# A change to a kernel

A Trainium2 kernel in Tile. Each change is traced through the code before it is run; then its result is given, and at the end why.

## The inputs

From the reference program:

~~~python
D_MODEL = 1024
BATCH = 1
SEQ = 512
DEPTH = 1
PLE_DIM = 256
RMS_EPS = 1e-6
ROPE_THETA = 10000.0
RET_HEADS = 8
RET_DK = D_MODEL // RET_HEADS
RET_DV = 2 * RET_DK
RET_CHUNK = 128
RET_QK_W = RET_HEADS * RET_DK
RET_V_W = RET_HEADS * RET_DV
NSA_HEADS = 16
NSA_GROUPS = 2
NSA_HPG = NSA_HEADS // NSA_GROUPS
NSA_DH = 64
NSA_Q_W = NSA_HEADS * NSA_DH
NSA_KV_W = NSA_GROUPS * NSA_DH
NSA_GATE_W = 3 * NSA_HEADS
CMP_LEN = 32
CMP_STRIDE = 16
CMP_HIDDEN = 256
SEL_BLOCK = 64
SEL_TOPN = 8
WINDOW = 512
NSA_QBLOCK = 64
FORCE_SCORE = 1e6
NEG_INF = -1e30
MLP_HIDDEN = 4 * D_MODEL
IN_SPLITS = [RET_QK_W, RET_QK_W, RET_V_W, RET_V_W, NSA_Q_W] + [NSA_KV_W] * 6 + [NSA_GATE_W]
D_IN = sum(IN_SPLITS)
kernel_name = "hybrid_retention_nsa_gated_block"
_drawn_inputs = setup_inputs
def setup_inputs(seed: int = 0) -> dict:
    key = jax.random.key(seed)
    ks = jax.random.split(key, 24)
    nrm = lambda k, shape, fan_in: jax.random.normal(k, shape, jnp.float32) * (fan_in ** -0.5)
    gain = lambda k, shape: 1.0 + 0.02 * jax.random.normal(k, shape, jnp.float32)
    L = DEPTH
    offs = jax.random.randint(ks[2], (BATCH, 1), 0, 1024, dtype=jnp.int32)
    return {
        "x": jax.random.normal(ks[0], (BATCH, SEQ, D_MODEL), jnp.float32),
        "p": jax.random.normal(ks[1], (DEPTH, BATCH, SEQ, PLE_DIM), jnp.float32),
        "positions": offs + jnp.arange(SEQ, dtype=jnp.int32)[None, :],
        "norm_mix_g": gain(ks[3], (L, D_MODEL)),
        "w_in": nrm(ks[4], (L, D_MODEL, D_IN), D_MODEL),
        "ret_gn_g": gain(ks[5], (L, RET_V_W)),
        "w_ret_o": nrm(ks[6], (L, RET_V_W, D_MODEL), RET_V_W),
        "cmp_pe_k": 0.1 * jax.random.normal(ks[7], (L, CMP_LEN, NSA_DH), jnp.float32),
        "cmp_k_w1": nrm(ks[8], (L, CMP_LEN * NSA_DH, CMP_HIDDEN), CMP_LEN * NSA_DH),
        "cmp_k_w2": nrm(ks[9], (L, CMP_HIDDEN, NSA_DH), CMP_HIDDEN),
        "cmp_pe_v": 0.1 * jax.random.normal(ks[10], (L, CMP_LEN, NSA_DH), jnp.float32),
        "cmp_v_w1": nrm(ks[11], (L, CMP_LEN * NSA_DH, CMP_HIDDEN), CMP_LEN * NSA_DH),
        "cmp_v_w2": nrm(ks[12], (L, CMP_HIDDEN, NSA_DH), CMP_HIDDEN),
        "w_nsa_o": nrm(ks[13], (L, NSA_Q_W, D_MODEL), NSA_Q_W),
        "w_merge_gate": nrm(ks[14], (L, D_MODEL, 2 * D_MODEL), D_MODEL),
        "w_out": nrm(ks[15], (L, D_MODEL, D_MODEL), D_MODEL),
        "norm_mlp_g": gain(ks[16], (L, D_MODEL)),
        "w_mlp_up": nrm(ks[17], (L, D_MODEL, MLP_HIDDEN), D_MODEL),
        "w_mlp_down": nrm(ks[18], (L, MLP_HIDDEN, D_MODEL), MLP_HIDDEN),
        "norm_ple_g": gain(ks[19], (L, D_MODEL)),
        "w_ple_gate": nrm(ks[20], (L, D_MODEL, D_MODEL), D_MODEL),
        "w_ple_proj": nrm(ks[21], (L, PLE_DIM, D_MODEL), PLE_DIM),
        "norm_final_g": gain(ks[22], (D_MODEL,)),
    }
def setup_inputs(seed=0):
    import zlib
    import numpy as np
    out = dict(_drawn_inputs(seed))
    spreads = {}
    factors = {'norm_mix_g': 4.362,
     'ret_gn_g': 8.0,
     'cmp_pe_k': 22.559,
     'cmp_pe_v': 30.16,
     'norm_mlp_g': 12.611,
     'norm_ple_g': 200.0,
     'norm_final_g': 22.487,
     'w_ple_gate': 21.688,
     'p': 8.0,
     'w_ple_proj': 8.0}
    for name, (base, spread) in spreads.items():
        noise = np.random.default_rng([zlib.crc32(name.encode()), seed]).standard_normal(out[name].shape)
        drawn = base * np.exp(spread * noise) if base else spread * noise
        out[name] = __import__('jax').numpy.asarray(drawn.astype(out[name].dtype))
    for name, factor in factors.items():
        out[name] = (out[name] * factor).astype(out[name].dtype)
    return out
~~~

## The kernel

This version passes the check below. Parts that the changes do not touch are left out, as marked.

~~~python
from contextlib import ExitStack
import numpy as np
import concourse.bass as bass
import concourse.tile as tile
from concourse import mybir
F32 = mybir.dt.float32
F32R = mybir.dt.float32r
I32 = mybir.dt.int32
AF = mybir.ActivationFunctionType
ALU = mybir.AluOpType
AX = mybir.AxisListType
PSUM = bass.MemoryType.PSUM
P = 128
S = 512
# ... lines 15 to 17 left out
NQ = 4
# ... lines 19 to 31 left out
class Piece:
    def __init__(self, src, n=1024, width=512, keep=None, mark=0):
        self.src, self.n, self.width = src, n, width
        self.keep, self.mark = keep, mark
        self.raw, self.hi, self.lo = None, {}, {}
        self.other = ()
        self.first = None
    def load(self, sp):
        if isinstance(self.src, list):
            for i, x in enumerate(self.src):
                w = self.n // len(self.src)
                sp.dma_start(self.raw[:, i * w : (i + 1) * w], x)
        else:
            sp.dma_start(self.raw, self.src)
    def parts(self, c0=0, c1=None):
        return [(self, i) for i in range(c0 // self.width, -(-(c1 or self.n) // self.width))] if self.width else [(self, 0)]
    def cols(self, c0, c1):
        i = c0 // self.width
        c = slice(c0 - i * self.width, c1 - i * self.width)
        return self.hi[i][:, c], self.lo[i][:, c]
class Item:
    def __init__(self, cost, pe=None, post=None, parts=(), look=None, apart=False, eager=False):
        self.cost, self.pe, self.post, self.parts = cost, pe, post, tuple(parts)
        self.apart = apart
        self.eager = eager
        self.look = (4 - len(self.parts) if self.parts else 0) if look is None else look
def weave(a, b):
    ta, tb = sum(i.cost for i in a) or 1, sum(i.cost for i in b) or 1
# ... lines 60 to 72 left out
        self.take, self.give = tuple(take), tuple(give)
        self.end = None
def arrange(ops, rings):
# ... lines 76 to 78 left out
    slot, out = {}, []
    ops = list(ops)
    while ops:
        best = None
        for i, op in enumerate(ops):
# ... lines 84 to 100 left out
        t, _, i = best
# ... lines 102 to 113 left out
def _layer_kernel(ctx, tc, a, out):
# ... lines 115 to 118 left out
    P_ = {}
    def open_(name, **kw):
        g = tc.tile_pool(name=name, reuse_waits="tile", **kw)
        P_[name] = g.__enter__()
# ... lines 123 to 128 left out
    wp = open_("wp", bufs=2)
    sm = open_("sm", bufs=2)
    dram = open_("dram", bufs=1, space=bass.MemoryType.DRAM)
    psp = open_("psp", bufs=1, space=PSUM)
    def bank(tag, shape=(P, S)):
        return psp.tile(list(shape), F32, tag=tag, name="ps_" + tag, bufs={"s": 2, "t": 2}.get(tag, 1))
# ... lines 135 to 138 left out
    def issue(p):
        if p.keep:
            if p.raw is None:
                p.raw = P_[p.keep].tile([P, p.n], F32, name=f"raw_{p.keep}_{p.mark}")
# ... lines 143 to 146 left out
            p.raw = wp.tile([P, p.n], F32, tag="raw", name="raw", bufs=3)
# ... lines 148 to 150 left out
    def part_tile(p, i, c, tag):
        if p.keep:
            return P_[p.keep].tile([P, c.stop - c.start], F32R, name=f"{tag}_{p.keep}_{p.mark}_{i}")
        if p.first is not None and (p.first + i) % 6 > 3:
            return P_["ew"].tile([P, c.stop - c.start], F32R, tag=tag, name=tag, bufs=2)
        return wp.tile([P, c.stop - c.start], F32R, tag=tag, name=tag, bufs=4)
    def split_part(p, i, low=True, eng=dve):
# ... lines 158 to 166 left out
        if low and i not in p.lo:
            p.lo[i] = part_tile(p, i, c, "lo")
            eng.tensor_tensor(p.lo[i], p.raw[:, c], p.hi[i].bitcast(F32), op=ALU.subtract)
# ... lines 170 to 177 left out
    def run(items):
        for it in items:
            order.extend(it.parts)
        for p, _ in order:
# ... lines 182 to 184 left out
        for it in items:
            for _ in it.parts:
                if not it.apart:
                    split(n, eng=pool if order[n][1] in order[n][0].other else dve)
                n += 1
            if it.pe:
                it.pe()
            for p, _ in it.parts:
                if not p.width and not p.keep:
                    used(p)
            if it.post and it.eager:
                it.post()
            ahead, j = it.look, n
            while ahead and j < len(order) and (order[j][0].raw is not None or order[j][0].keep):
                ahead -= bool(order[j][0].width)
                split(j, ahead > 0, pool if order[j][1] in order[j][0].other else dve)
                j += 1
            if it.pe and it.cost > 0.25:
                for fn in [deferred.pop(0) for _ in range(len(deferred))]:
                    fn()
            if it.post and not it.eager:
                it.post()
    def mm3(ps, sh, sl, mh, ml, first, last, again=False):
        pe.matmul(ps, sh, mh, start=first, stop=False, skip_group_check=again)
        pe.matmul(ps, sh, ml, start=False, stop=False, skip_group_check=again)
        pe.matmul(ps, sl, mh, start=False, stop=last, skip_group_check=again)
    def dense(tag, pieces, xs, post, nsub=2, off=0):
# ... lines 212 to 214 left out
        its, seen = [], set()
        for part in np.array_split(np.arange(nk), nsub):
            mine = [mats[i] for i in part]
            new = []
            for p, c, _ in mine:
# ... lines 220 to 229 left out
            fin = (lambda: post(st["ps"])) if part[-1] == nk - 1 else None
# ... lines 231 to 253 left out
    def parts(pool_, t, tag, name, late=False, **kw):
# ... lines 255 to 257 left out
        low = lambda: dve.tensor_tensor(lo, t, hi.bitcast(F32), op=ALU.subtract)
# ... lines 259 to 263 left out
    T = {"blk": {}}
# ... lines 265 to 274 left out
    for name in ("w_mlp_up", "w_mlp_down"):
        wb[name] = a[name].rearrange("(q i) k (j c) -> i j q k c", i=2, j=2)
        sums[name] = {x: dram.tile([16, P, S], F32, name=f"{x}_{name}") for x in ("s1", "s2", "s3", "s4")}
    def sum_steps(chunks):
        copies, adds = [], {}
        for c, (name, q0) in enumerate(chunks):
            q = slice(q0, q0 + 2)
            w = lambda i, j: wb[name][i, j, q].rearrange("q k c -> k q c")
            t = {x: v[q].rearrange("q k c -> k q c") for x, v in sums[name].items()}
            copies.append([(t["s1"], w(1, 1)), (t["s3"], w(0, 0)), (t["s2"], w(0, 0)), (t["s4"], w(0, 1))])
            for l, level in enumerate(([("s1", w(1, 0)), ("s3", w(1, 0))], [("s2", t["s1"])], [("s4", t["s2"])])):
                adds.setdefault(c + l, []).extend((t[x], src) for x, src in level)
        return [[lambda x=x: act.dma_start(*x) for x in g] for g in copies], [[lambda x=x: pool.dma_start(*x, accum_op=ALU.add, max_dma_last_dim=4 * S) for x in adds[n]] for n in sorted(adds)]
    def token_rstd(accs, tag, where="t"):
        def sums():
            ps = bank(where)
            for t in range(NQ):
                for i, acc in enumerate(accs):
                    pe.matmul(ps[:, 2 * t : 2 * t + 2], T[acc][:, t * P : (t + 1) * P], ones[:, 0:2], start=i == 0, stop=i == len(accs) - 1)
            T["ss"] = ps
        def after():
            v = sm.tile([P, NQ], F32, tag=tag + "v", name="v")
            dve.tensor_scalar(v, T["ss"][:, 0 : 2 * NQ].rearrange("p (t o) -> p t o", o=2)[:, :, 0], 1.0 / D, EPS, op0=ALU.mult, op1=ALU.add)
            T[tag] = rsqrt(v, NQ, tag)
        return Item(0.3, sums, after)
# ... lines 300 to 305 left out
    items = []
    add = items.append
    def tables():
        H = S // 2
        def angles():
            ang, kk, kh = T["tb"] = [*(P_["n1"].tile([P, S], F32, name=f"tb{i}") for i in range(2)), P_["nx"].tile([P, S], F32, tag="nr1", name="tb2")]
            dve.tensor_copy(kk[:, 0:H], T["pos_i"])
            for i, ci in enumerate((C_INVN, C_INVR)):
                dve.tensor_scalar_mul(ang[:, i * H : (i + 1) * H], kk[:, 0:H], cst[:, ci : ci + 1])
            dve.tensor_scalar(kk, ang, float(1.0 / (2 * np.pi)), MAGIC, op0=ALU.mult, op1=ALU.add)
            dve.tensor_scalar_add(kk, kk, -MAGIC)
        def turns_():
# ... lines 318 to 320 left out
            dve.tensor_tensor(kk, kk, kh, op=ALU.subtract)
# ... lines 322 to 329 left out
        def ends(n, name, cs, o):
            ang, kk, _ = T["tb"]
            s_ = slice(n * H, n * H + H)
            r_ = slice(64 * o, 64 * o + 64)
            for i in range(2):
                x_ = slice(64 * i, 64 * i + 64)
                c_ = slice(H * i, H * i + H)
# ... lines 337 to 340 left out
        return [Item(0, None, f) for f in (angles, turns_, lambda: folded(0), lambda: folded(1), *(lambda x=x, o=o: ends(*x, o) for x in ((0, "n", C_SGNN), (1, "r", C_SGNR)) for o in range(2)))]
# ... lines 342 to 345 left out
    w_pp = [Piece(a["w_ple_proj"][i]) for i in range(2)]
    NV = 304
    w_nv = [Piece(a["w_nvg"][:, 3 * c : min(3 * c + 3, KT), :].rearrange("p k n -> p (k n)"), NV * min(3, KT - 3 * c), NV) for c in range(3)]
# ... lines 349 to 394 left out
    for nh in range(2):
        for t in range(NQ):
# ... lines 397 to 416 left out
            if (nh, t) == (0, 3):
                bc = over_partitions("n0", lambda: T["rb"])
                add(token_rstd(("acc", "acc_b"), "n0"))
            elif (nh, t) == (1, 1):
                add(bc)
    def make_h(k):
        if k < KT:
            t = T["ht", k] = P_["a0"].tile([P, S], F32, tag="ht", name="ht", bufs=3)
            dve.scalar_tensor_tensor(t, T["xT"][:, k, :], gains[:, G_MIX + k : G_MIX + k + 1], T["rb"], op0=ALU.mult, op1=ALU.mult)
            act.activation(T["h"][k][0], t, AF.Copy)
        if k:
            dve.tensor_tensor(T["h"][k - 1][1], T["ht", k - 1], T["h"][k - 1][0].bitcast(F32), op=ALU.subtract)
# ... lines 429 to 433 left out
    def rope_nsa(ps, scale=1.0, add=True):
        t1 = P_["nx"].tile([P, S], F32, tag="nr1", name="nr1")
        t2 = P_["nx"].tile([P, S], F32, tag="nr2", name="nr2")
        dve.stream_shuffle(t2, ps, HALF_SHUFFLE)
        dve.scalar_tensor_tensor(t1, ps, scale, T["cos_n"], op0=ALU.mult, op1=ALU.mult)
        dve.scalar_tensor_tensor(t2, t2, scale, T["sin_n"], op0=ALU.mult, op1=ALU.mult)
        if not add:
            return t1, t2
        pool.tensor_tensor(t1, t1, t2, op=ALU.add)
        return t1
    def post_nv():
        vcat = T["vcat"]
        for t in range(NQ):
# ... lines 447 to 450 left out
            dve.tensor_tensor(vcat[:, :, :, t, 64:128], vv, vcat[:, :, :, t, 0:64].bitcast(F32), op=ALU.subtract)
        dve.tensor_scalar(gate, gate, 0.5, 0.5, op0=ALU.mult, op1=ALU.add)
    for k in range(KT):
        add(Item(0, None, lambda k=k: make_h(k + 2) if k + 2 <= KT else None))
# ... lines 455 to 462 left out
    def cmp_start():
        n1 = open_("n1", bufs=1)
        T["dup"] = [n1.tile([P, 2, S], F32, name=f"dup{i}") for i in range(2)]
        T["pes"] = n1.tile([P, 2, 16], F32, name="pes")
        T["w2"] = n1.tile([P, 2, 2, 128], F32, name="w2")
        sp.dma_start(T["pes"], a["cmp_pe"])
        sp.dma_start(T["w2"], a["cmp_w2"])
        T["mask"] = n1.tile([P, 256], F32, tag="gl1", name="mask")
# ... lines 471 to 476 left out
    w_cmp = [[Piece(a["cmp_w1"][i, c], width=0, keep="oret") for c in range(4)] for i in range(2)]
    def load_cmp(i, c):
        p = w_cmp[i][c]
        p.raw = T["o_ret"][:, 2 * c : 2 * c + 2, :].rearrange("p a b -> p (a b)")
        sp.dma_start(p.raw, p.src)
    def blocks(i, groups=(0, 1)):
        if 0 in groups:
            T["blk"][i] = P_["n1"].tile([P, 16, 64], F32, tag="blk", name="blk")
# ... lines 485 to 506 left out
    def post_key(br):
# ... lines 508 to 510 left out
        def take(t1):
            for g in range(2):
# ... lines 513 to 516 left out
                d2 = T["kc2"][g][:, 32:].rearrange("p (b r j) -> p b r j", b=NQ, r=2)[:, :, br, :]
                act.activation(d1[r_], src, AF.Copy)
                act.activation(d1[o_], src, AF.Copy)
                pool.tensor_tensor(d2[r_], src, d1[r_].bitcast(F32), op=ALU.subtract)
                pool.tensor_tensor(d2[o_], src, d1[r_].bitcast(F32), op=ALU.subtract)
        return post
    vc = dense("t", [Piece(a["w_nsa"][1])], hs, post_vc)
    kc = dense("s", [Piece(a["w_nsa"][0])], hs, post_kc)
    ks = dense("d", [Piece(a["w_nsa"][2])], hs, post_key(0))
    kw = dense("v", [Piece(a["w_nsa"][3])], hs, post_key(1))
    def compress(i):
        w1 = w_cmp[i]
        st = {}
        its = []
        for c2 in range(2):
            def go(c2=c2):
                if c2 == 0:
                    st["pc"] = bank("st"[i])
                for c in (2 * c2, 2 * c2 + 1):
                    for j in range(4):
                        jj = 4 * c + j
                        r0 = 64 * (j % 2)
                        pe.matmul(st["pc"][r0 : r0 + 62, 0:256], T["blk"][i][:, jj, 0:62], w1[c].raw[:, j * 256 : (j + 1) * 256], start=jj < 2, stop=jj >= 14)
            def post(c2=c2):
# ... lines 541 to 545 left out
                n1 = P_["n1"]
                pc = st["pcs"] = n1.tile([64, 256], F32, tag="pcs", name="pcs")
                act.activation(pc[0:62], st["pc"][64:126, 0:256], AF.Copy)
                dve.tensor_tensor(pc[0:62], pc[0:62], st["pc"][0:62, 0:256], op=ALU.add)
                pc = pc[0:62]
                sq = st["sq"] = n1.tile([64, 256], F32, tag="gl1", name="gl1")
                act.activation(sq[0:62], pc, AF.Square)
                dve.tensor_scalar(sq[0:62], sq[0:62], 0.044715, 1.0, op0=ALU.mult, op1=ALU.add)
                dve.tensor_tensor(sq[0:62], sq[0:62], pc, op=ALU.mult)
            its.append(Item(1.8, go, post, w1[2 * c2].parts() + w1[2 * c2 + 1].parts(), eager=True))
        def gelu():
            sq = st["sq"]
            gl = st["gl"] = P_["n1"].tile([64, 256], F32, tag="gl2", name="gl2")
# ... lines 559 to 565 left out
        def turned():
            st["ht"] = P_["n1"].tile([P, 2, 64], F32, tag="ht", name="ht")
            dve.tensor_copy(st["ht"][:, :, 0:62], st["pt"][:, :, 0:62])
        its.append(Item(0.3, turn, turned))
        def second():
            p2 = st["p2"] = bank("st"[i], (P, 2, 64))
            ht = st["ht"]
            if i == 0:
                for k in range(2):
                    pe.matmul(p2[:, 0, 0:62], T["w2"][:, 0, k, :], ht[:, k, 0:62], start=k == 0, stop=k == 1)
            else:
                for g in range(2):
                    for k in range(2):
                        pe.matmul(p2[0:31, g, :], ht[:, k, 31 * g : 31 * g + 31], T["w2"][:, 1, k, 0:64], start=k == 0, stop=k == 1)
        def store():
            p2 = st["p2"]
            if i == 0:
                for g in range(2):
# ... lines 584 to 586 left out
                    dve.scalar_tensor_tensor(k2[:, 0:31], p2[:, 0, c], 0.0625, k1[:, 0:31].bitcast(F32), op0=ALU.mult, op1=ALU.subtract)
                    act.activation(k1[:, 31:32], ones[:, 0:1], AF.Copy, scale=0.0)
                    act.activation(k2[:, 31:32], ones[:, 0:1], AF.Copy, scale=0.0)
            else:
# ... lines 591 to 593 left out
                dve.scalar_tensor_tensor(vcmp[0:31, :, 64:128], p2[0:31], 0.5, vcmp[0:31, :, 0:64].bitcast(F32), op0=ALU.mult, op1=ALU.subtract)
# ... lines 595 to 602 left out
    R = [dict() for _ in range(NH)]
    def rope_ret(h, which):
        def post(ps):
            rw = P_["rw"]
            t1 = rw.tile([P, S], F32, tag="t1", name="rope1")
            t2 = rw.tile([P, S], F32, tag="t2", name="rope2")
            cos, sin = T["cos_r"], T["sin_r"]
            dve.tensor_tensor(t1, ps, cos, op=ALU.mult)
            dve.tensor_tensor(t2[0:64], ps[64:128], sin[64:128], op=ALU.mult)
            dve.tensor_tensor(t2[64:128], ps[0:64], sin[0:64], op=ALU.mult)
            dve.tensor_tensor(t1, t1, t2, op=ALU.add)
            R[h][which] = parts(rw, t1, "r" + which, "r" + which, late=True)
        return post
    def head_dense(h):
        its = []
# ... lines 618 to 620 left out
        for e in range(2):
# ... lines 622 to 625 left out
            its += dense("dv"[e], [Piece(a["w_ret_qkg"][h, 2 + e])], hs, post_g)
        wv = [Piece(a["w_ret_v"][h, c]) for c in range(2)]
        def post_v():
# ... lines 629 to 633 left out
            def low():
                for i in range(2):
                    o2 = slice(2 * i, 2 * i + 2)
                    dve.tensor_tensor(vl[:, o2, :], R[h]["pv"][i], vh[:, o2, :].bitcast(F32), op=ALU.subtract)
# ... lines 638 to 651 left out
        its += dense("t", [Piece(a["w_ret_qkg"][h, 0])], hs, rope_ret(h, "q"))
        its += dense("t", [Piece(a["w_ret_qkg"][h, 1])], hs, rope_ret(h, "k"))
        return its
    def head_core(h):
        r = R[h]
        r["in"] = []
        its = []
        def inner(m2):
            def go():
                r["pi"] = [bank("t"), bank("t")]
                for i in range(2):
                    mb = 2 * m2 + i
# ... lines 664 to 666 left out
            def post():
                for i in range(2):
                    mb = 2 * m2 + i
# ... lines 670 to 683 left out
        def post():
# ... lines 685 to 694 left out
            on = r["on"] = P_["rw"].tile([P, NQ, 256], F32, tag="on", name="on")
            def normed():
                for nb in range(NQ):
                    dve.tensor_scalar(on[:, nb, :], po[:, nb, :], mv[:, nb, 0:1], rs[:, nb : nb + 1], op0=ALU.subtract, op1=ALU.mult)
# ... lines 699 to 705 left out
        def gated():
            r["ret"] = []
            for e in range(2):
# ... lines 709 to 714 left out
                defer(lambda lo=lo, hi=hi, t=t: dve.scalar_tensor_tensor(lo, t, 0.5, hi.bitcast(F32), op0=ALU.mult, op1=ALU.subtract))
                r["ret"].append((hi, lo))
        its.append(Item(0.9, turn, gated, eager=h == NH - 1))
        return its
    def ret_out(pr):
        its = []
        for n2 in range(KT // 2):
            p = Piece(a["w_ret_o"][pr, n2])
# ... lines 723 to 732 left out
    def mixed(dense_items, core_items, at=(2, 4, 5, 8)):
        o, core, n = [], dict(zip(at, core_items)), 0
        for it in dense_items:
            o.append(it)
            if it.cost > 2:
# ... lines 738 to 747 left out
    items += [vc[0], tb[0], vc[1], Item(0, lambda: close("a0")), Item(0, ret_start), tb[1], v0[0], tb[2], v0[1], tb[3], v0[2], tb[4], b1[0]]
    items += [v0[3], tb[5], b1[1], Item(0, None, round_consts), kc[0], tb[6], kc[1], tb[7], ks[0], c1[0], ks[1], kw[0], c1[1], kw[1], c1[2], b0[0]]
    items += [sil0, g0[0], b0[1], g0[1], c1[3], g0[2], c0[0], g0[3], c1[4], c0[1], qk0[0], c0[2], qk0[1], c0[3], qk0[2], qk0[3], c0[4]]
    chunks = [(name, 4 * qt + i) for qt in range(NQ) for name in wb for i in (0, 2)]
# ... lines 752 to 756 left out
    def among(its, steps):
        o, n = [], 0
        for i, it in enumerate(its):
            o.append(it)
            while n < len(steps) * (i + 1) // len(its):
                o.append(Item(0, None, steps[n]))
                n += 1
        return o
    for h in range(1, NH):
        its = among(mixed(head_dense(h), head_core(h - 1)), folds_[len(folds_) * (h - 1) // 6 : len(folds_) * h // 6])
        if h == 1:
            its.append(Item(0, lambda: close("n1")))
        items += its
        if h % 2 == 0:
            items += ret_out(h // 2 - 1)
    q_cat = [None] * 4
    def q_rope(quad, pr, ps):
        st = {}
        def turn():
            st["t"], st["t2"] = rope_nsa(ps(), add=False)
        def both():
            pool.tensor_tensor(st["t"], st["t"], st["t2"], op=ALU.add)
# ... lines 779 to 784 left out
        def lo():
            for o in range(2):
# ... lines 787 to 789 left out
                pool.tensor_tensor(qc[o_], st["t"][r_], qc[r_].bitcast(F32), op=ALU.subtract)
        return turn, both, hi, lo
    def q_items(i, tag):
# ... lines 793 to 797 left out
        return dense(tag, [Piece(a["w_nsa"][4 + i])], hs, post)
    add(Item(0, lambda: open_("q", bufs=2)))
    items += mixed(sum((q_items(i, "dvdt"[i]) for i in range(4)), []), head_core(NH - 1), (2, 3, 4, 7))
    add(Item(0, lambda: close("rw")))
    items += ret_out(3)
# ... lines 803 to 811 left out
    class Unit:
        def __init__(self, quad, qt):
            self.quad, self.qt, self.g = quad, qt, quad // 2
            self.qs = slice(qt * P, (qt + 1) * P)
            self.nk = (qt + 1) * P
            self.blocks = [(kb, br) for kb in range(qt + 1) for br in range(2)]
            if qt == 3:
                self.spans, self.base = [(0, 512, 32), (512, 1024, 544)], 0
            else:
                self.spans, self.base = [(224, 512, 0)] + ([(512, 512 + 256 * qt, 288)] if qt else []), 256
            self.t, self.pt = {}, {}
        def begin(self):
# ... lines 824 to 827 left out
            self.pr = aw.tile([P, 4, 2, self.nk], F32, tag=f"pr{self.qt}", name="pr")
            self.s = {}
        def scores(self, j):
            qc = q_cat[self.quad]
            k1, k2 = T["kc1"][self.g], T["kc2"][self.g]
            if j == 0:
                self.begin()
                if self.qt == 3:
                    self.pc = bank("t", (P, 4, 32))
                    for i in range(4):
                        pe.matmul(self.pc[:, i, :], qc[:, i, self.qs], k1[:, 0:32], start=True, stop=False)
                        pe.matmul(self.pc[:, i, :], qc[:, i, self.qs], k2[:, 0:32], start=False, stop=True)
            s = self.s[j] = bank("s", (P, 2 * S))
            dg = self.base + 256 * self.qt
            for lo, hi, kcol in self.spans:
                n = hi - lo
                diag = lo <= dg < hi
                pe.matmul(s[:, lo:hi], qc[:, j, self.qs], k1[:, kcol : kcol + n], start=True, stop=False)
                pe.matmul(s[:, lo:hi], qc[:, j, self.qs], k2[:, kcol : kcol + n], start=False, stop=not diag)
                if diag:
                    pe.matmul(s[:, dg : dg + 256], ident_r, mask_r, start=False, stop=True)
        def seen(self, j):
            return self.s[j][:, self.base : self.base + 256 * (self.qt + 1)].rearrange("p (b r j) -> p r b j", r=2, j=P)
        def maxima(self, j):
            cadd = cst[:, C_CADD + 32 * self.qt : C_CADD + 32 * self.qt + 32]
            dve.tensor_reduce(self.nm[:, j, :], self.seen(j), axis=AX.XY, op=ALU.max, negate=True)
            if self.qt < 3:
                dve.tensor_tensor(self.sc[:, j, :], self.s[j][:, 224:256], cadd, op=ALU.add)
            elif j == 0:
                dve.tensor_tensor(self.sc, self.pc, cadd.unsqueeze(1).broadcast_to([P, 4, 32]), op=ALU.add)
# ... lines 858 to 866 left out
        def cmp_shift(self):
            cm = P_["aw"].tile([P, 4], F32, tag="cm", name="cm", bufs=2)
            dve.tensor_reduce(cm, self.sc, axis=AX.X, op=ALU.max)
            dve.tensor_tensor(self.sc, self.sc, cm.unsqueeze(2).broadcast_to([P, 4, 32]), op=ALU.subtract)
# ... lines 871 to 877 left out
        def gated(self):
            sc, rr = self.sc, self.rr
            gv = gate[:, self.qt, :].rearrange("p (b h) -> p h b", b=3)[:, 4 * self.quad : 4 * self.quad + 4, :]
            pool.tensor_tensor(rr, rr, gv, op=ALU.mult)
            if self.qt == 0:
# ... lines 883 to 894 left out
        def low_c(self):
            dve.tensor_tensor(T["pch"][32:64], self.ptc[0:32], T["pch"][0:32].bitcast(F32), op=ALU.subtract)
# ... lines 897 to 908 left out
        def low(self, i):
            lo = P_["aw"].tile([P, S], F32R, tag="ptl", name="ptl", bufs=2)
            dve.tensor_tensor(lo, self.t[i], self.pt[i][0].bitcast(F32), op=ALU.subtract)
# ... lines 912 to 921 left out
        def take_sum(self):
            of = T["nsa"][self.quad][:, :, self.qs]
# ... lines 924 to 927 left out
        def ops(self, index, q_ready, before):
# ... lines 929 to 933 left out
            qt, nb = self.qt, len(self.blocks)
            cols = sum(hi - lo for lo, hi, _ in self.spans)
            tag = f"pr{qt}"
            s, mx, ex = [], [], []
            for j in range(4):
                first = j == 0
                s.append(op("pe", cols / 1200 + 0.11 + 0.85 * (first and qt == 3), lambda j=j: self.scores(j), q_ready + s[-1:],
                            take=["s"] + [tag] * first + ["t"] * (first and qt == 3)))
                mx.append(op("dve", 0.07 + self.nk / 480 + (0.1 if qt < 3 else 0.2 * first), lambda j=j: self.maxima(j), s[-1:],
                             give=[("t", s[0])] * (first and qt == 3)))
# ... lines 944 to 953 left out
            first, t = last, tc_
# ... lines 955 to 960 left out
            op("dve", 0.67, self.take_sum, [low], give=[("ol", low), ("v", first)])
            return out, s, t
    def fill_ops(p, prio, post):
# ... lines 964 to 968 left out
        raw = op("dma", 3.5, None, take=["raw"])
# ... lines 970 to 974 left out
        for k, it in enumerate(dense("d", [p], hs, lambda ps: st.update(ps=ps), 8)):
            i = k // 4
            last = op("pe", 0.65, it, [los[i], last], take=["d"] * (k == 0), give=[("hi", his[i]), ("lo", los[i])] * (k % 4 == 3))
            if k == 0:
                first = last
        post(op, lambda: st["ps"], last, first)
        return out
    def gate_ret(n, prio):
        o = lambda: T["o_ret"][:, n, :]
        def post(op, ps, last, first):
            th = op("act", 0.48, lambda: act.activation(ps(), ps(), AF.Tanh, scale=0.5), [last])
            op("dve", 0.66, lambda: dve.scalar_tensor_tensor(o(), ps(), 1.0, o(), op0=ALU.add, op1=ALU.mult), [th], give=[("d", first)])
        return fill_ops(Piece(a["w_merge_gate"][n]), prio, post)
    th = {}
    def gate_nsa(n, prio):
# ... lines 990 to 992 left out
        def post(op, ps, last, first):
            op("act", 0.48, lambda: tanh(ps), [last], give=[("d", first)])
        return fill_ops(Piece(a["w_merge_gate"][8 + n]), prio, post)
    q_done = {0: [], 1: [], 2: [], 3: []}
    q_taken = {}
    def q_fill(i, prio):
        quad, pr = i // 2, i % 2
        def post(op, ps, last, first):
            rope, both, hi, lo = q_rope(quad, pr, ps)
            r = op("dve", 2.0, rope, [last], take=["nr"], give=[("d", first)])
# ... lines 1003 to 1007 left out
        return fill_ops(Piece(a["w_nsa"][4 + i]), prio, post)
    units = [Unit(quad, qt) for quad in range(4) for qt in (0, 3, 2, 1)]
    fill = [gate_ret(n, at) for n, at in enumerate((6.5, 18, 7.5, 18, 11, 1.5, 15.5, 1))]
    fill += [gate_nsa(n, at) for n, at in enumerate((15, 10, -2))]
    fill += [q_fill(4 + n, at) for n, at in enumerate((-1.5, 4.5, 4.5, 8.5))]
    for quad in (0, 1):
        q_taken[quad] = Op("dma", 0.0, None, take=["q"])
    ops = [q_taken[0], q_taken[1]] + sum(fill, [])
    scored, turned = {}, None
    for i, u in enumerate(units):
# ... lines 1018 to 1020 left out
    for quad, s_ in scored.items():
        ops.append(Op("dma", 0.0, None, s_, give=[("q", q_taken[quad])]))
    rings = {"s": 2, "t": 2, "v": 1, "d": 1, "pth": 2, "ptl": 2, "pch": 1, "ol": 1, "raw": 3, "hi": 4, "lo": 4, "nr": 1, "q": 2}
    rings.update({f"pr{qt}": 1 for qt in range(NQ)})
    ops = arrange(ops, rings)
    copies2 = sum(copies2, [])
    every = len(ops) // (len(copies2) + 2)
    for i, op in enumerate(ops):
# ... lines 1029 to 1038 left out
    adds2 = sum(adds2, [])
    merge_at = len(items)
# ... lines 1041 to 1056 left out
    def gate_items(n):
# ... lines 1058 to 1060 left out
        return dense(next_bank(), [Piece(a["w_merge_gate"][8 + n])], hs, post)
    def merge_items(n):
        def post_m(ps):
# ... lines 1064 to 1069 left out
            dve.scalar_tensor_tensor(lo, t, 0.5, hi.bitcast(F32), op0=ALU.mult, op1=ALU.subtract)
            ms.append((hi, lo))
        return dense(next_bank(), [Piece(a["w_nsa_o"][n])], (lambda: T["nsa_p"], KT), post_m)
    for q, it in enumerate(gate_items(3) + gate_items(3 + 1)):
        items += [it, Item(0, None, lambda q=q: nsa_parts(q))]
    for n in range(KT):
        items += merge_items(n)
        if n + 3 + 2 < KT:
            items += gate_items(n + 3 + 2)
    def out_start():
# ... lines 1080 to 1089 left out
        open_("ew", bufs=2, side="right")
    add(Item(0, out_start))
    SEVEN = ("x00", "x10", "x11", "t1", "t2", "t3", "t4")
    def seventh(x, k, of="gt"):
# ... lines 1094 to 1097 left out
    def taken(x, k, v, sign=1.0, of="gt"):
        hi, lo = seventh(x, k, of)
        act.activation(hi, v, AF.Copy, scale=sign)
        if sign == 1.0:
            defer(lambda: dve.tensor_tensor(lo, v, hi.bitcast(F32), op=ALU.subtract))
        else:
            defer(lambda: dve.scalar_tensor_tensor(lo, v, sign, hi.bitcast(F32), op0=ALU.mult, op1=ALU.subtract))
    def combined(n, g):
        x = T["x1"][n]
        H = S // 2
        k = n % 4
        if n < 4:
            t = T["gf32"][k] = P_["gp"].tile([P, S], F32, name=f"gf{k}")
            act.activation(t, x, AF.Copy, scale=gains[:, g + n : g + n + 1])
            taken("x00", k, t[:, :H])
            def differ():
                d = T["gd", k] = P_["gp"].tile([P, H], F32, name=f"gd{k}")
                dve.tensor_tensor(d, t[:, :H], t[:, H:], op=ALU.subtract)
                taken("t1", k, d)
            differ()
            return
        t = P_["ew"].tile([P, S], F32, tag="t1", name="gf")
        act.activation(t, x, AF.Copy, scale=gains[:, g + n : g + n + 1])
        t0, d = T["gf32"][k], T["gd", k]
        taken("x10", k, t[:, :H])
        taken("x11", k, t[:, H:])
        pool.tensor_tensor(d, d, t[:, H:], op=ALU.add)
        pool.tensor_tensor(t0[:, H:], t[:, H:], t0[:, H:], op=ALU.subtract)
        pool.tensor_tensor(t0[:, :H], d, t[:, :H], op=ALU.subtract)
        def rest():
            taken("t2", k, d, -1.0)
            taken("t3", k, t0[:, H:])
            taken("t4", k, t0[:, :H])
        defer(rest)
    def gained(n, g, acc, mlp=False):
        x = T["x1"][n]
        if mlp:
            combined(n, g)
        else:
            hi, lo = T["gx"][n]
            gc = gains[:, g + n : g + n + 1]
            act.activation(hi, x, AF.Copy, scale=gc)
            defer(lambda: dve.scalar_tensor_tensor(lo, x, gc, hi.bitcast(F32), op0=ALU.mult, op1=ALU.subtract))
        if n == 0:
            T[acc] = P_["ew"].tile([P, S], F32, tag="acc" if mlp else "acc2", name="acc", bufs=2 if mlp else 1)
            act.activation(T[acc], x, AF.Square)
        else:
            sq = P_["ew"].tile([P, S], F32, tag="sq" if mlp else "sq2", name="sq", bufs=2)
            act.activation(sq, x, AF.Square)
            dve.tensor_tensor(T[acc], T[acc], sq, op=ALU.add)
    for n in range(KT):
        def load_x(n=n):
            T["xs", n] = P_["ew"].tile([P, S], F32, tag="xs", name="xs")
            sp.dma_start(T["xs", n], a["xT"][:, n, :])
        def post_x(ps, n=n):
            dve.tensor_tensor(T["x1"][n], ps, T["xs", n], op=ALU.add)
            defer(lambda: gained(n, G_MLP, "acc1", True))
        add(Item(0, load_x))
        items += dense(next_bank(), [Piece(a["w_out"][n])], (lambda: ms, KT), post_x)
    H = S // 2
    class Pair:
        def __init__(self, name, q):
            self.q = q
            w, t = wb[name], sums[name]
            self.w = {"m1": w[0, 0, q], "m2": w[0, 1, q], "p4": w[1, 1, q], "p5": t["s1"][q], "p6": t["s2"][q], "p7": t["s3"][q], "p3": t["s4"][q]}
        def product(self, name, piece, col):
            ps_, x, first = {"p5": ("b", "t1", True), "m1": ("a", "x00", True), "m2": ("c", "x10", True), "p6": ("a", "t2", False), "p3": ("b", "x11", False),
                             "p7": ("a", "t3", False), "p4": ("a", "t4", False)}[name]
            def go():
                if first:
                    tag = {"a": "dv"[self.q % 2], "b": "t", "c": "s"}[ps_]
                    setattr(self, ps_, bank(tag, (P, H)))
                ps = getattr(self, ps_)
                for k in range(4):
                    mm3(ps, *piece.cols(col + k * P, col + k * P + P), *seventh(x, k, self.of), first and k == 0, k == 3, not first)
            return Item(1.4, go, getattr(self, "after_" + name), piece.parts(col, col + S), 5)
        def after_p5(self):
            self.s5 = P_["ew"].tile([P, H], F32, tag="sq", name="s5")
            act.activation(self.s5, self.b, AF.Copy)
        def after_m1(self):
            self.s = P_["ew"].tile([P, S], F32, tag="xs", name="s12")
            act.activation(self.s[:, :H], self.a, AF.Copy)
        def after_m2(self):
            self.r0 = P_["ew"].tile([P, S], F32, tag="t1", name="r0")
            dve.tensor_tensor(self.r0[:, :H], self.c, self.s[:, :H], op=ALU.add)
        def after_p6(self):
            act.activation(self.s[:, H:], self.a, AF.Copy)
        def after_p3(self):
            dve.tensor_tensor(self.r0[:, H:], self.b, self.s[:, H:], op=ALU.add)
            self.row0()
        def after_p7(self):
            self.r1 = P_["ew"].tile([P, S], F32, tag="acc", name="r1")
            dve.tensor_tensor(self.r1[:, H:], self.a, self.s5, op=ALU.add)
            self.half1()
        def after_p4(self):
            self.row1()
    class Up(Pair):
        of = "gt"
        def row0(self):
            k, r0 = self.q % 4, self.r0
            d = self.d = P_["ew"].tile([P, H], F32, tag="hd", name="hd", bufs=2)
            if k == 0:
                hid_start()
            dve.scalar_tensor_tensor(r0, r0, 0.0, r0, op0=ALU.max, op1=ALU.mult)
            pool.tensor_tensor(d, r0[:, :H], r0[:, H:], op=ALU.subtract)
            taken("x00", k, r0[:, :H], of="ht")
            defer(lambda: taken("t1", k, d, of="ht"))
        def half1(self):
            n = self.r1[:, H:]
            dve.scalar_tensor_tensor(n, n, 0.0, n, op0=ALU.min, op1=ALU.mult)
            taken("x11", self.q % 4, n, of="ht")
        def row1(self):
            k, d, r0, r1 = self.q % 4, self.d, self.r0, self.r1
# ... lines 1211 to 1222 stand in the diff
    def hid_start():
        T["ht"] = {(i, k): [P_["hid"].tile([P, S if i < 3 else H], F32R, tag=f"h{x}{i}{k}", name="ht") for x in "hl"] for k in range(4) for i in range(4)}
    class Down(Pair):
        of = "ht"
        def added(self, n, r, op):
            dve.tensor_tensor(r, r, T["rb2"], op=ALU.mult)
            x = T["x1"][n]
            dve.tensor_tensor(x, x, r, op=op)
            if self.q // 4 == NQ - 1:
                defer(lambda: gained(n, G_PLE, "acc2"))
        def row0(self):
            self.added(2 * (self.q % 4), self.r0, ALU.add)
        def half1(self):
            pass
# ... lines 1237 to 1257 stand in the diff
        return it
    def mlp_start():
        close("gp", "mp", "oret")
        fp = open_("fp", bufs=1)
        T["gf"] = fp.tile([P, D], F32, name="gf")
        T["ss2"] = fp.tile([P, NQ, 3], F32, name="ss2")
        open_("hid", bufs=1)
    def gx_start():
        T["gx"] = [tuple(P_["xp"].tile([P, S], F32R, tag=f"gt{x}{i % 4}{i // 4}", name="gx") for x in "hl") for i in range(KT)]
    def load_pp():
        xp = P_["xp"]
        free = [f"gt{x}{i}{k}" for k in (2, 3) for i in range(4) for x in "hl"]
        T["x2"] = [xp.tile([P, S], F32R, tag=free[i], name="x2t").bitcast(F32) for i in range(8)]
        T["pp8"] = [xp.tile([P, S], F32R, tag=free[8 + i], name="ppx").bitcast(F32) for i in range(8)]
    def one_pp(i):
        if i < 8:
            sp.dma_start(T["pp8"][i], pp_dram[:, i // 2, i % 2 * S : i % 2 * S + S])
        else:
            sp.dma_start(T["gf"], a["norm_final_g"].broadcast_to([P, D]))
    def x2(t, c0, c1):
        i = c0 // S
        return T["x2"][2 * t + i][:, c0 - i * S : c1 - i * S]
    def pp(t, c0, c1):
# ... lines 1281 to 1298 stand in the diff
        open_("fw", bufs=1)
        for p in w_pg[1]:
            issue(p)
    add(Item(0, ple_start))
    def turn_x(t, f2):
        f = slice(f2 * S, (f2 + 1) * S)
        def go():
            T["xt"] = bank("t")
            for k in range(4):
                pe.transpose(T["xt"][:, k * P : (k + 1) * P], T["x1"][4 * f2 + k][:, t * P : (t + 1) * P], ident)
        return Item(0.44, go, lambda: dve.tensor_tensor(x2(t, f.start, f.stop), T["xt"], pp(t, f.start, f.stop), op=ALU.add))
    def rhalf():
        T["rh"] = sm.tile([P, NQ], F32, tag="rh", name="rh")
        dve.tensor_scalar_mul(T["rh"], T["n2"], 0.5)
    pw = {}
    def finish(t, c0, c1, ps, col, gained_=True):
        f = slice(c0, c1)
        x = lambda: x2(t, c0, c1)
        st = {}
        def gate_():
            st["th"] = P_["ew"].tile([P, S], F32, tag="t1", name="pth")
            act.activation(st["th"][:, : c1 - c0], ps(), AF.Tanh, scale=T["rh"][:, t : t + 1])
        def take():
            th = st["th"][:, : c1 - c0]
            dve.tensor_tensor(th, th, pp(t, c0, c1), op=ALU.mult)
            dve.tensor_tensor(x(), x(), th, op=ALU.add)
        def square():
            sq = P_["ew"].tile([P, S], F32, tag="sq", name="sq")
            act.activation(sq[:, : c1 - c0], x(), AF.Square, accum_out=T["ss2"][:, t, col : col + 1])
            if gained_:
                pool.tensor_tensor(x(), x(), T["gf"][:, f], op=ALU.mult)
        return gate_, take, square
    def deliver(t, cols):
        st = {}
        def factors():
            ss = T["ss2"][:, t, :]
            v = sm.tile([P, 1], F32, tag="fv", name="fv")
            dve.tensor_scalar(v, ss[:, 0:1], 1.0 / D, EPS, op0=ALU.mult, op1=ALU.add)
            for c in range(1, cols):
                dve.scalar_tensor_tensor(v, ss[:, c : c + 1], 1.0 / D, v, op0=ALU.mult, op1=ALU.add)
            st["r"] = rsqrt(v, 1, "fn")
        def scaled():
            r = st["r"]
            if t < 2:
                o = P_["fw"].tile([P, D], F32, tag="o", name="o", bufs=2)
                o0, o1 = (o[:, i * S : i * S + S] for i in range(2))
            else:
                o0, o1 = (P_["ew"].tile([P, S], F32, tag=("xs", "acc")[t - 2], name="o") for _ in range(2))
            rows = slice(t * P, (t + 1) * P)
            act.activation(o0, x2(t, 0, S), AF.Copy, scale=r[:, 0:1])
            (act if cols == 3 else sp).dma_start(out[rows, 0:S], o0)
            if cols == 3:
                c = S + S // 2
                dve.tensor_scalar_mul(o1[:, : S // 2], x2(t, S, c), r[:, 0:1])
                dve.scalar_tensor_tensor(o1[:, S // 2 :], x2(t, c, D), r[:, 0:1], T["gf"][:, c:], op0=ALU.mult, op1=ALU.mult)
            else:
                dve.tensor_scalar_mul(o1, x2(t, S, D), r[:, 0:1])
            sp.dma_start(out[rows, S:], o1)
        return factors, scaled
    w_pg = [[Piece(a["w_ple_gate"][nh, c], keep="fw" if nh else None, mark=c) for c in range(4)] for nh in range(2)]
    def ple(nh, t, k, ps, c0=0, c1=S):
        kk = k % 2
        w = w_pg[nh][k // 2].cols(kk * S + c0, kk * S + c1)
        mm3(ps[:, : c1 - c0], T["gx"][k][0][:, t * P : (t + 1) * P], T["gx"][k][1][:, t * P : (t + 1) * P], *w, k == 0, k == KT - 1)
    first = []
    for k in range(KT):
        for t in range(NQ):
            def go(k=k, t=t):
                if k == t == 0:
                    for i, x in enumerate(("d", "v", "s", "s")):
                        pw[0, i] = bank(x)
                ple(0, t, k, pw[0, t])
            first.append(Item(0.65, go, None, [(w_pg[0][k // 2], k % 2)] if t == 0 else ()))
            if k > 1 and t % 2:
                first.append(Item(0.0, None, lambda i=2 * (k - 2) + t // 2: split_part(w_pg[1][i // 2], i % 2, True, pool)) if 2 * (k - 2) + t // 2 < 8 else Item(0))
    turns = [turn_x(t, f2) for f2 in range(2) for t in range(NQ)]
    items += weave(first[:16], turns[:4])
    items += [token_rstd(("acc2",), "n2"), Item(0, None, rhalf)]
    items += weave(first[16:], turns[4:])
    behind = []
# ... lines 1379 to 1384 left out
    for t in range(NQ):
        for c0, c1 in ([(0, S)] if t < NQ - 1 else [(0, S // 2), (S // 2, S)]):
            for k2 in range(4):
# ... lines 1388 to 1393 left out
                for _ in range(2):
# ... lines 1395 to 1405 left out
    items += [Item(0, None, f) for f in [*behind, *scaled]]
    run(items)
    close("fw", "fp", "ew", "xp", "psp", "dram", "sm", "wp", "const")
# ... lines 1409 to 1414 left out
def _constants():
# ... lines 1416 to 1420 left out
    for qt in range(NQ):
        seen = 16 * n[None, :] + 31 <= (qt * P + i)[:, None]
        c[:, C_CADD + 32 * qt : C_CADD + 32 * qt + 32] = np.where(seen, 0.0, NEG)
        if qt == 0:
# ... lines 1425 to 1437 left out
def layout(x, p, positions, norm_mix_g, w_in, ret_gn_g, w_ret_o, cmp_pe_k, cmp_k_w1, cmp_k_w2, cmp_pe_v, cmp_v_w1, cmp_v_w2,
           w_nsa_o, w_merge_gate, w_out, norm_mlp_g, w_mlp_up, w_mlp_down, norm_ple_g, w_ple_gate, w_ple_proj, norm_final_g):
# ... lines 1440 to 1442 left out
    rq, rk, rv, rg, nq, kc, vc, ksl, vsl, kw, vw, ng = (w[:, s:e] for s, e in zip(col[:-1], col[1:]))
# ... lines 1444 to 1457 left out
    return {
# ... lines 1459 to 1477 left out
        "w_mlp_up": _tiles(w_mlp_up[0])[0],
        "w_mlp_down": _tiles(w_mlp_down[0]).reshape(NQ * KT, P, NQ, 2, P).transpose(0, 1, 3, 2, 4).reshape(NQ * KT, P, D),
# ... lines 1480 to 1482 left out
def kernel(**inputs):
# ... lines 1484 to 1487 left out
    for name, v in layout(**{k: np.asarray(v) for k, v in inputs.items()}).items():
        v = np.ascontiguousarray(v)
        arrays[f"in_{name}_dram"] = v
        aps[name] = nc.dram_tensor(f"in_{name}_dram", v.shape, mybir.dt.from_np(v.dtype), kind="ExternalInput").ap()
    out = nc.dram_tensor("out_0_dram", (S, D), F32, kind="ExternalOutput").ap()
# ... lines 1493 to 1496 left out
~~~

## The check

Each version is built for the chip and then run in the instruction-level simulator with its race detector on. The run must end, and the outputs must be finite and agree with the reference within bounds. A version can fail by a data race, a semaphore race, a deadlock, NaN or inf, wrong values, a read of memory that it has not written, or a refusal by the build. The simulator fills memory that was never written with NaN and refuses most reads of bytes that still belong to an earlier tile. Tile gives a tile its slot at its first write; tiles of one tag take their slots in the order in which the code first writes them, while other ready work may be reordered; a deadlock over slots is found when the kernel is built.

## Change 1, to the kernel above

~~~diff
--- before.py
+++ after.py
@@ -1211,12 +1211,11 @@
             act.activation(r1[:, :H], self.a, AF.Copy)
             dve.scalar_tensor_tensor(r1[:, :H], r1[:, :H], 0.0, r1[:, :H], op0=ALU.min, op1=ALU.mult)
             taken("x10", k, r1[:, :H], of="ht")
-            d2 = P_["ew"].tile([P, H], F32, tag="hd", name="hd", bufs=2)
-            pool.tensor_tensor(d2, d, r1[:, H:], op=ALU.add)
+            pool.tensor_tensor(d, d, r1[:, H:], op=ALU.add)
             pool.tensor_tensor(r0[:, H:], r1[:, H:], r0[:, H:], op=ALU.subtract)
-            pool.tensor_tensor(r0[:, :H], d2, r1[:, :H], op=ALU.subtract)
+            pool.tensor_tensor(r0[:, :H], d, r1[:, :H], op=ALU.subtract)
             def rest():
-                taken("t2", k, d2, -1.0, "ht")
+                taken("t2", k, d, -1.0, "ht")
                 taken("t3", k, r0[:, H:], of="ht")
                 taken("t4", k, r0[:, :H], of="ht")
             defer(lambda: defer(rest))
@@ -1237,21 +1236,28 @@
         def row1(self):
             act.activation(self.r1[:, :H], self.a, AF.Copy)
             self.added(2 * (self.q % 4) + 1, self.r1, ALU.subtract)
-    def seven(kind, name, qt):
+    def steps_of(kind, name, qt):
         qs = [kind(name, 4 * qt + i) for i in range(4)]
         order_ = [("p5", 0), ("m1", 0), ("p5", 1), ("m1", 1), ("m2", 0)] if kind is Up else [("m1", 0), ("p5", 0), ("m1", 1), ("p5", 1), ("m2", 0)]
         for i in range(2):
             order_ += [("p6", i)] + [("m1", i + 1)] * (i > 0) + [("p3", i), ("p7", i), ("p5", i + 2), ("m2", i + 1), ("p4", i)]
-        order_ += [("p6", 2), ("m1", 3), ("p3", 2), ("m2", 3), ("p7", 2), ("p6", 3), ("p4", 2), ("p7", 3), ("p3", 3), ("p4", 3)]
+        order_ += [("p6", 2), ("m1", 3), ("p3", 2), ("m2", 3), ("p6", 3), ("p7", 2), ("p3", 3), ("p4", 2), ("p7", 3), ("p4", 3)]
         assert len(set(order_)) == len(order_) == 28
         pooled = {(x, i) for x in ("m2", "p3") for i in range(4)} | ({("p7", 3)} if kind is Up else {("m1", 0), ("m1", 1)})
+        return [(qs[i], x, (x, i) in pooled) for x, i in order_]
+    def mlp():
+        flat, ends = [], []
+        for qt in range(NQ):
+            for kind, name in ((Up, "w_mlp_up"), (Down, "w_mlp_down")):
+                more = steps_of(kind, name, qt)
+                flat = flat[:-1] + more[:1] + flat[-1:] + more[1:] if flat else more
+                ends.append(len(flat))
         out_ = []
-        for i in range(0, 28, 2):
-            pc = Piece([qs[q].w[x] for x, q in order_[i : i + 2]])
-            pc.first, T["part"] = T["part"], T["part"] + 2
-            pc.other = {c for c in range(2) if order_[i + c] in pooled}
-            out_ += [qs[q].product(x, pc, c * S) for c, (x, q) in enumerate(order_[i : i + 2])]
-        return out_
+        for i in range(0, len(flat), 2):
+            pc = Piece([pair.w[x] for pair, x, _ in flat[i : i + 2]])
+            pc.first, pc.other = i, {c for c in range(2) if flat[i + c][2]}
+            out_ += [flat[i + c][0].product(flat[i + c][1], pc, c * S) for c in range(2)]
+        return [out_[i:j] for i, j in zip([0] + ends, ends)]
     def over_squared():
         it = over_partitions("n1", lambda: T["rb2"], "s")
         it.post = lambda: act.activation(T["rb2"], T["bc"], AF.Square)
@@ -1281,18 +1287,13 @@
         i = c0 // S
         return T["pp8"][2 * t + i][:, c0 - i * S : c1 - i * S]
     add(Item(0, mlp_start))
-    T["part"] = 0
-    u0 = seven(Up, "w_mlp_up", 0)
-    items += u0[:8] + [token_rstd(("acc1",), "n1", "s")] + u0[8:14] + [over_squared()] + u0[14:]
-    items += seven(Down, "w_mlp_down", 0)
-    items += seven(Up, "w_mlp_up", 1)
+    st_ = mlp()
+    items += st_[0][:8] + [token_rstd(("acc1",), "n1", "s")] + st_[0][8:14] + [over_squared()] + st_[0][14:] + st_[1] + st_[2]
     items[merge_at:] = among(items[merge_at:], adds2)
-    items += seven(Down, "w_mlp_down", 1)
-    for qt in (2, 3):
-        items += seven(Up, "w_mlp_up", qt)
-        dn = seven(Down, "w_mlp_down", qt)
-        items += [*dn[:4], Item(0, gx_start), Item(0, load_pp), *among(dn[4:], [lambda i=i: one_pp(i) for i in range(9)])] if qt == 3 else dn
-    for it in items[-6:]:
+    items += sum(st_[3:7], [])
+    dn = st_[7]
+    items += [*dn[:4], Item(0, gx_start), Item(0, load_pp), *among(dn[4:], [lambda i=i: one_pp(i) for i in range(9)])]
+    for it in dn[-6:]:
         it.look = 3
     def ple_start():
         close("hid")
~~~

### Trace

1. The diff, hunk by hunk.
 - Hunk 1, `Up.row1`: the second `hd` tile `d2` goes. `d` is updated in place on Pool and later read for `t2`.
 - Hunk 2, `seven` becomes `steps_of` plus `mlp()`. The tail order changes to `p6 3, p7 2, p3 3, p4 2, p7 3, p4 3`. The last product of each stage swaps with the first of the next, and weight pieces may join two stages. Touched: PSUM tags d, v, t, s; `ew` tags xs, sq, t1, acc, hd; rings raw, hi, lo.
 - Hunk 3, item assembly: stages are slices of 28, and `look = 3` goes to `dn[-6:]`.

2. Who still needs the old `d` when row1 overwrites it? `row0` (post of p3 q) defers `taken("t1", k, d)`. The next item issues its hi, and the item after that issues its lo. The tightest q is 3: p3 3, then p4 2 (x00 lo, t1 hi), p7 3 (t1 lo), Down m1 0, and p4 3 with row1. Both reads of the old value are traced first. For q=0, p7 0, p5 2 and m2 1 stand between. Pool then writes `d`, and Tile orders Pool after the ACT and DVE reads. The arithmetic is the same: r0[:, :H] = (d + r1[:, H:]) - r1[:, :H], and t2 = -d. `combined` has the same form.

3. Can `hd` with 2 slots jam? One tile per q lives from p3 q to the t2 lo. That lo comes three items after p4 q, through `defer(lambda: defer(rest))` and the defer in `taken`. For q=1: p4 1, p6 2 (outer), m1 3 (rest), p3 2 (lo, before its post). At p3 3 tiles d(2) and d(3) are live, and d(1) is fully read. Two slots suffice.

4. Lists by hand. Up0 gives 28 entries. Adding Down0 gives flat[0:27] = Up0 without its last, [27] = Down m1 0, [28] = Up p4 3, [29..55] = the rest of Down. Adding Up1 gives [54] = Down p7 3, [55] = Up1 p5 0, [56] = Down p4 3, [57] = Up1 m1 0. `ends` = 28, 56, ..., 224, all even, so slices never cut a piece. `out_` has 224 products. `pc.first = i` gives 0, 2, ..., as `T["part"]` did.

5. Is a mixed piece legal? `load` copies each list element into its own half of n=1024. Each source is one q entry of [P, S], from `wb` or a DRAM sum. `product` receives `c * S` and `cols` picks the half. `flat[i + c][0].product` binds the right pair, so `self.of` stays "gt" or "ht" per product.

6. Is the operand of the early Down m1 0 complete? It reads ht x00 for k 0..3. x00 k=3 is written at post p3 3 (hi) and in item p4 2 (lo). Items p7 3 and then Down m1 0 follow. Down p5 0 needs t1 k=3, whose lo is in item p7 3. Down m2 0 needs x10 k=3: hi in post Up p4 3, lo in the next item. Down p6 0 needs t2 k=3. After Up p4 3 come p5 0 (outer), m1 1 (rest, hi), p5 1 (lo), m2 0, p6 0. All four writes precede their reads, with one item of margin for t2.

7. The other boundary: Up p5 0 before Down p4 3. It reads gt t1, which no stage writes. Down p4 3 still reads the old ht t4. `hid_start` runs only in post Up p3 0, later, so name and slot stay with the old tiles. The late `rest` of the previous Up has long run, so it cannot write into the new `T["ht"]`.

8. PSUM. Tag d: a(2) is last read in row1 of p4 2, and Down m1 0 at 27 comes after p4 2 at 25. Tag v: a(3) ends with p4 3 at 28; Down m1 1 takes v at 30. At the other boundary Down p4 3 at 56 precedes Up m1 1. Tag t, two banks: b(q) lives p5 to p3. Up1 p5 0 at 55 comes after both b(2) and b(3) are read. Each `a` still sees m1, p6, p7, p4 in order, and `b` sees p5 then p3. `skip_group_check` is set on the continued group, and the bank has no second group that could clear its bits.

9. Does the new tail break a data order? p3 3 needs s[:, H:] from p6 3, two items earlier, and r0 from m2 3. p7 3 adds s5 from p5 3. p4 3 uses r1 from p7 3 and r0 from p3 3. Down adds into or subtracts from separate x1 rows.

10. `ew` rings of two. xs: s(3) takes s(1)'s slot after p3 1; Down s(0) takes s(2)'s after p3 2. sq: Down s5(0) comes after p7 2. t1: r0(3) is first written in post m2 3. r0(1)'s last read, t4 lo, is in item p3 2, before it. Down r0(0) is written at m2 0, while r0(2)'s last lo was in item Up p4 3. Down r0(1) comes after r0(3)'s lo in Down p5 1. acc: r1(3) takes r1(1)'s slot after p4 1 and its lo. No new first write is traced ahead of the old tile's reads.

11. The DRAM sums. Up1 p5 0 rides in piece 27 instead of 28, so the load of `t["s1"][4]` comes one piece earlier. A read traced before its add would give wrong values. The split of chunks into `adds2` is left out, so this cannot be counted exactly. `among` still spreads over `items[merge_at:]` up to the end of `st_[2]`, as before. The added Down1 m1 0 reads raw `w[0, 0, q]`, not a sum.

12. `st_[7]` starts with Up3 p4 3, the last reader of gt. `gx_start` and `load_pp` come after `dn[:4]`, hence after it. Their slots are taken only at first write, so no gt read follows.

13. Splits at the end. Parts 222 and 223 are in wp; parts 224 on have `first` None and use wp too. With look 3, item 221 splits 224 (slot of 218), 222 splits 225 (219), 223 splits 226 (222). Each old part is used by then. Look 5 at 221 would reach 226 before 222 is used, and `dn[-6:]` covers 218..223.

14. In Down3, `gained` for n=6 now precedes n=5. n=0 still comes first and creates `acc2`; the rest are sums. gx 5 and 7 are filled in the first items after their posts. gx 7 is written during the first ple items and read only at k=7.

15. Forecast: every traced lifetime and operand closes. The riskiest new access is Down m1 0 and the following products reading ht while the last Up row is unfinished. It is closed by the order `("p3", 3), ("p4", 2), ("p7", 3)` ahead of the swap, with the double defer ending in Down p5 1 before p6 0. The remainder of doubt is the unseen chunk split and the issue code.

Verdict before the run: it passes the check (chance of passing: 85 in 100).

### Result

The version passed the check.

## Why change 1 passed

A near version deadlocked:

~~~text
DeadlockException: Deadlock detected!
Tile hd_9382 (needed by I-9383, InstTensorTensor from kernel.py::1215) is waiting for a slot of tag 'hd' (without tag= or offset=, a tile's tag is its name) of pool 'ew' (bufs=2); all of that tag's slots are held by hd_9266, hd_9354.
Tile raw_9424 (needed by I-9425, InstDMACopy from kernel.py::43) is waiting for a slot of tag 'raw' (without tag= or offset=, a tile's tag is its name) of pool 'wp' (bufs=3); all of that tag's slots are held by raw_9285, raw_9327, raw_9372.
Tile ps_v_9484 (needed by I-9485, InstMatmult from kernel.py::208) is waiting for a slot of tag 'v' of pool 'psp' (bufs=1); all of that tag's slots are held by ps_v_9221.
[cut]
~~~

From that version to this one:

~~~diff
--- before.py
+++ after.py
@@ -1212,10 +1212,9 @@
             dve.scalar_tensor_tensor(r1[:, :H], r1[:, :H], 0.0, r1[:, :H], op0=ALU.min, op1=ALU.mult)
             taken("x10", k, r1[:, :H], of="ht")
-            d2 = P_["ew"].tile([P, H], F32, tag="hd", name="hd", bufs=2)
-            pool.tensor_tensor(d2, d, r1[:, H:], op=ALU.add)
+            pool.tensor_tensor(d, d, r1[:, H:], op=ALU.add)
             pool.tensor_tensor(r0[:, H:], r1[:, H:], r0[:, H:], op=ALU.subtract)
-            pool.tensor_tensor(r0[:, :H], d2, r1[:, :H], op=ALU.subtract)
+            pool.tensor_tensor(r0[:, :H], d, r1[:, :H], op=ALU.subtract)
             def rest():
-                taken("t2", k, d2, -1.0, "ht")
+                taken("t2", k, d, -1.0, "ht")
                 taken("t3", k, r0[:, H:], of="ht")
                 taken("t4", k, r0[:, :H], of="ht")
~~~

The place that could most easily break is tag `hd` of pool `ew`, two slots, under the new tail `("p3", 3), ("p4", 2), ("p7", 3), ("p4", 3)`. `row0` of q=3 now takes its `d` before `row1` of q=2 has run, so d(2) and d(3) are both live at `p4 2`.

The near version then allocated a third tile, `d2`, for `pool.tensor_tensor(d2, d, r1[:, H:], op=ALU.add)`. That add is itself a reader of d(2), and d(3) waits for its own later `row1`. The message agrees: I-9383, an InstTensorTensor, needs hd_9382 while hd_9266 and hd_9354 hold both slots. They are likely d(2) and d(3). The waits on `raw` and `ps_v` are likely downstream.

The line that holds is `pool.tensor_tensor(d, d, r1[:, H:], op=ALU.add)`: it needs no new slot. The values stay right because both reads of the old `d` for `t1` are traced before it.

The old order put `("p4", 2)` before `("p3", 3)`, so d(2) and d2(2) filled the two slots and d(3) could follow. The deciding rule, that a tile waits for a free slot of its tag, comes from the message; the counts come from the code.

On a chip. No chip run of this version is shown, and a pass in the simulator leaves that open.

The trace in hindsight. The forecast was right. Step 3 decided it: one `hd` tile per q, d(1) fully read in item `p3 2`, and d(2) with d(3) live at `p3 3`. Step 2 supplies the other half, that the old value is no longer needed.

Step 2 has one false phrase: "The tightest q is 3". Three products stand between `p3` and `p4` for q=0 (`p7 0`, `p5 2`, `m2 1`) and for q=1 (`p7 1`, `p5 3`, `m2 2`) as well, so q=0, 1 and 3 tie.

Step 11 left the chunk split open and the closing step also the issue code; the split is left out of the print and `issue` is printed only in part. The pass settles them for the checker only.

To carry over. When a reordering starts one unit's temporary before the previous unit's is consumed, count the live tiles of that tag at each first write, and count separately an output tile whose producing instruction also reads an old tile of the same tag.
